# A change to a kernel

A Trainium2 kernel in Tile. Each change is traced through the code before it is run; then its result is given, and at the end why.

## The inputs

From the reference program:

~~~python
D_MODEL = 1024
BATCH = 1
SEQ = 1024
DEPTH = 1
CHUNK = 64
EPS = 1e-6
RWKV_HEAD = 64
RWKV_HEADS = 8
RWKV_WIDTH = RWKV_HEADS * RWKV_HEAD
DECAY_LORA = 64
ICLR_LORA = 64
GATE_LORA = 128
GN_EPS = 64e-5
MLSTM_HEADS = 4
MLSTM_DK = 64
MLSTM_DV = 128
MLSTM_QK = MLSTM_HEADS * MLSTM_DK
MLSTM_WIDTH = MLSTM_HEADS * MLSTM_DV
CONV_WIDTH = 4
GATE_SOFTCAP = 15.0
MIX_WIDTH = RWKV_WIDTH + MLSTM_WIDTH
RWKV_COLS = 3 * RWKV_WIDTH + DECAY_LORA + ICLR_LORA + GATE_LORA
MLSTM_COLS = 2 * MLSTM_QK + 2 * MLSTM_WIDTH + 2 * MLSTM_HEADS
IN_COLS = RWKV_COLS + MLSTM_COLS
N_GROUPS = 4
EXPERTS_PER_GROUP = 8
N_EXPERTS = N_GROUPS * EXPERTS_PER_GROUP
TOP_K = 2
D_EXPERT = 256
kernel_name = 'hybrid_rwkv7_mlstm_hmoe_block'
~~~

The reference program's inputs, by name, type and shape:

~~~text
x: float32 [1, 1024, 1024]
c: float32 [1, 1024]
ada_w: float32 [1, 1024, 6144]
ada_b: float32 [1, 6144]
mix_norm_w: float32 [1, 1024]
w_in: float32 [1, 1024, 3336]
rwkv_mu: float32 [1, 1792]
rwkv_w0: float32 [1, 512]
rwkv_w_up: float32 [1, 64, 512]
rwkv_a0: float32 [1, 512]
rwkv_a_up: float32 [1, 64, 512]
rwkv_g_up: float32 [1, 128, 512]
rwkv_k_k: float32 [1, 512]
rwkv_k_a: float32 [1, 512]
rwkv_r_k: float32 [1, 8, 64]
rwkv_gn_w: float32 [1, 512]
rwkv_gn_b: float32 [1, 512]
mlstm_conv_w: float32 [1, 4, 512]
mlstm_conv_b: float32 [1, 512]
mlstm_i_b: float32 [1, 4]
mlstm_f_b: float32 [1, 4]
mlstm_hn_w: float32 [1, 512]
w_out: float32 [1, 1024, 1024]
ffn_norm_w: float32 [1, 1024]
moe_w_group: float32 [1, 1024, 4]
moe_b_group: float32 [1, 4]
moe_w_router: float32 [1, 1024, 32]
moe_b_router: float32 [1, 32]
moe_w_gate: float32 [1, 32, 1024, 256]
moe_w_up: float32 [1, 32, 1024, 256]
moe_w_down: float32 [1, 32, 256, 1024]
final_norm_w: float32 [1024]
~~~

## The kernel

This version passes the check below. Parts that the changes do not touch are left out, as marked.

~~~python
from contextlib import ExitStack
import math
import concourse.bass as bass
import concourse.tile as tile
from concourse import mybir
from concourse._compat import with_exitstack
from concourse.masks import make_identity
F32 = mybir.dt.float32
F32R = mybir.dt.float32r
BF16 = mybir.dt.bfloat16
I32 = mybir.dt.int32
AF = mybir.ActivationFunctionType
ALU = mybir.AluOpType
AX = mybir.AxisListType
PSUM = bass.MemoryType.PSUM
DRAM = bass.MemoryType.DRAM
P = 128
D = 1024
S = 1024
KD = D // P
NT = S // P
T = 64
NC = S // T
SH = 512
CU = SH // T
# ... lines 26 to 29 left out
def f32(n):
    return max(4 * n, 256) / 2400.0
def f1(n):
    return n / 2400.0
LAT = dict(split=3.56, split2=1.5, fetch=4.0, job=1.5, prep0=2.5, prep1=3.06, prep2=11.15, v=0.11, lev1=1.06, lev2=0.35, lev3=1.09, lev4=0.9,
           s1=0.63, s2=0.85, s3=0.51, post1=12.11, post2=5.87, vcm=2.41, gates=20.0, d1=5.0, d2=2.14, d3=0.8, d4=13.0, solve=34.0,
# ... lines 36 to 40 left out
class Block:
    def __init__(self, ctx, tc, aps):
# ... lines 43 to 45 left out
        self.const = ctx.enter_context(tc.tile_pool(name="const", bufs=1))
        self.dram = ctx.enter_context(tc.tile_pool(name="dscr", bufs=1, space=DRAM))
        self.img = {}
        self.psum = ctx.enter_context(tc.tile_pool(name="psum", bufs=1, space=PSUM))
    def tp(self, shape=(P, 512)):
        return self.psum.tile(list(shape), F32, tag="tp", name="tp", bufs=3)
    def lane(self, j):
        return self.psum.tile([P, 512], F32, tag=f"lane{j}", name="lane", bufs=1)
# ... lines 54 to 56 left out
    def identity(self):
        self.ident = self.const.tile([P, P], F32, name="ident")
        make_identity(self.nc, self.ident)
    def constants(self):
# ... lines 61 to 63 left out
        with self.tc.tile_pool(name="ctmp", bufs=1, side="right") as tmp:
# ... lines 65 to 126 left out
    def silu_c(self, tmp):
        nc = self.nc
        pt = self.tp()
        nc.tensor.transpose(pt[:, :KD], self.crow, self.ident[:KD, :KD])
        ch = tmp.tile([P, 2, KD], F32, name="chalf")
        nc.vector.tensor_scalar(ch[:, 0], pt[:, :KD], 0.5, None, op0=ALU.mult)
        nc.scalar.activation(ch[:, 1], ch[:, 0], AF.Tanh)
        self.csil = self.const.tile([P, KD], F32, name="csil")
        nc.vector.scalar_tensor_tensor(self.csil, ch[:, 1], 1.0, ch[:, 0], op0=ALU.add, op1=ALU.mult)
    def columns(self, tmp):
# ... lines 137 to 139 left out
        pt = self.tp()
        nc.tensor.transpose(pt[:, :n], rows, self.ident[:n, :n])
# ... lines 142 to 160 left out
    def rsqrt(self, eng, pool, x, tag, bufs=2):
# ... lines 162 to 169 left out
    def ada_first(self, pool):
# ... lines 171 to 185 left out
        for q in range(4):
            with self.tc.high_priority(offset=20000):
                acc = pool.tile([P, 2, n], F32, tag="adq", name="ada_acc", bufs=3)
                for k in range(KD):
                    w = ws[8 * q + k]
                    cs = self.csil[:, k:k + 1]
                    if k < KV:
                        t = pool.tile([P, 2, n], F32, tag="adp", name="ada_p", bufs=3)
                        nc.scalar.activation(t, w, AF.Copy, scale=cs)
# ... lines 195 to 219 left out
    def ada_rest(self, pool):
# ... lines 221 to 240 left out
        pt = self.tp()
        nc.tensor.transpose(pt[0:32, 0:P], self.modc.rearrange("p q k -> p (q k)"), self.ident)
# ... lines 243 to 262 left out
    def h_first(self, hpool, pool, xs):
# ... lines 264 to 268 left out
        with self.tc.high_priority(offset=40000):
            nc.vector.tensor_scalar(s[:, 1], s[:, 0], 1.0 / D, 1e-6, op0=ALU.mult, op1=ALU.add)
            self.rsqrt(nc.vector, pool, s[:, 1], "xrs4", 1)
            for i, t in enumerate(xs):
                if i % 2:
                    nc.scalar.activation(t, t, AF.Copy, scale=s[:, 1, i:i + 1])
# ... lines 275 to 277 left out
        for k in range(KD):
            pt = self.tp()
            for j in range(4):
                nc.tensor.transpose(pt[:, j * P:(j + 1) * P], xs[j][:, k * P:(k + 1) * P], self.ident)
            nc.scalar.copy(xT[:, k], pt)
        self.h_tiles(hpool)
        def close(k):
            hi, lo = self.hT
            sc, bi = self.avm[:, k:k + 1], self.shm[:, k:k + 1]
            nc.scalar.activation(hi[:, k], xT[:, k], AF.Identity, bias=bi, scale=sc)
# ... lines 288 to 290 left out
    def h_second(self, hpool, pool):
# ... lines 292 to 302 left out
        for k in range(KD):
            pt = self.tp()
            for j in range(4):
                nc.tensor.transpose(pt[:, j * P:(j + 1) * P], xs[j][:, k * P:(k + 1) * P], self.ident)
            sc, bi = self.avm[:, k:k + 1], self.shm[:, k:k + 1]
            v = pool.tile([P, SH], F32, tag="hv", name="hv", bufs=1)
            nc.scalar.activation(hi[:, k], pt, AF.Identity, bias=bi, scale=sc)
# ... lines 310 to 313 left out
    def y_split(self, k, t, cs=slice(0, SH)):
        hi, lo = (x[:, k, cs] for x in self.hT)
        self.nc.scalar.copy(hi, t)
# ... lines 317 to 380 left out
    def split_w(self, raw, q, pool=None):
# ... lines 382 to 386 left out
        nc.scalar.copy(hi, raw)
        (nc.gpsimd if q else nc.vector).tensor_tensor(lo, raw, hi.bitcast(F32), op=ALU.subtract)
        return hi, lo
    def shift_out(self, ps, mu_i, out, h):
# ... lines 391 to 394 left out
        nc.scalar.activation(out, ps, AF.Copy, scale=omu)
# ... lines 396 to 417 left out
    def lora_gd(self, pool, h, ps):
        gd = pool.tile([P, SH], F32, tag="gd", name="gd", bufs=2)
        self.shift_out(ps, 13, gd, h)
        self.nc.scalar.activation(gd, gd, AF.Tanh, scale=0.5)
# ... lines 422 to 436 left out
    def add(self, gen, last=False):
# ... lines 438 to 481 left out
        job.at = b.weave.now + LAT['fetch']
# ... lines 483 to 531 left out
EL, OL = slice(0, T), slice(T, P)
# ... lines 533 to 543 left out
    def tile(self, name, shape, bufs=1, tag=None):
        return self.b.sp.tile([P] + list(shape), F32, tag=tag or name, name=name, bufs=bufs)
def ch(t):
# ... lines 547 to 594 left out
def unit_prep(u):
# ... lines 596 to 600 left out
    nc.scalar.activation(sq, k, AF.Square, scale=col['rwkv_k_k'][:, p:p + 1])
    yield 0, LAT['prep0']
    sw = tile("sw", [SH], bufs=1)
    aa = tile("aa", [SH], bufs=1)
    ps = self.tp()
    nc.tensor.matmul(ps, self.wa[EL, p * P:(p + 1) * P], wd[EL], start=True, stop=True)
    nc.scalar.activation(sw, ps, AF.Tanh, bias=half['rwkv_w0'][:, p:p + 1], scale=0.5)
    nc.vector.tensor_scalar(sw, sw, 0.5, 0.5, op0=ALU.mult, op1=ALU.add)
    ps = self.tp()
    nc.tensor.matmul(ps, self.wa[OL, p * P:(p + 1) * P], wd[OL], start=True, stop=True)
    nc.scalar.activation(aa, ps, AF.Tanh, bias=half['rwkv_a0'][:, p:p + 1], scale=0.5)
    pn = self.tp()
    for i in range(IU):
        nc.tensor.matmul(pn[:, 2 * i:2 * i + 2], sq[:, i * P:(i + 1) * P], self.headsel, start=True, stop=True)
    nrm = tile("nrm", [2 * IU], bufs=2)
    nc.vector.tensor_scalar(nrm, pn[:, 0:2 * IU], 1e-24, None, op0=ALU.max)
    self.rsqrt(nc.vector, self.sp, nrm, "nrs")
    cs = tile("cs", [SH], bufs=2)
    nc.vector.tensor_tensor_scan(cs, self.cmask, sw, 0.0, op0=ALU.mult, op1=ALU.add)
    Wp = tile("Wp", [CU, T + 1])
    nc.gpsimd.memset(Wp[:, :, 0:1], 1.0)
    Ei = tile("Ei", [SH], tag="sw", bufs=1)
    nc.scalar.activation(Wp[:, :, 1:], ch(cs), AF.Exp, scale=-EXPH)
    nc.scalar.activation(Ei, cs, AF.Exp, scale=EXPH)
    WT = tile("WT", [CU], bufs=2)
    nc.gpsimd.tensor_copy(WT, Wp[:, :, T])
    yield 2 * f32(512) + 0.8, LAT['prep1']
    pt = self.tp()
    for j in range(IU):
        for e, es in ((0, EL), (1, OL)):
            nc.tensor.matmul(pt[es, j * P:(j + 1) * P], nrm[:, 2 * j + e:2 * j + e + 1].to_broadcast([P, T]), self.ident,
                             start=True, stop=True)
    kk = tile("kk", [SH])
    nc.vector.scalar_tensor_tensor(kk, k, half['rwkv_k_k'][:, p:p + 1], pt, op0=ALU.mult, op1=ALU.mult)
    yield f32(512), 0
    yield lambda: u.jobs[1].done
    r = u.r
    AR = tile("AR", [CU, 2, T], bufs=2)
    nc.gpsimd.tensor_tensor(AR[:, :, 1, :], ch(r), Wp[:, :, 1:], op=ALU.mult)
    nc.vector.scalar_tensor_tensor(AR[:, :, 0, :], ch(kk), -2.0, Wp[:, :, 0:T], op0=ALU.mult, op1=ALU.mult)
    BK = tile("BK", [CU, 2, T])
    nc.vector.scalar_tensor_tensor(kk, aa, 1.0, kk, op0=ALU.add, op1=ALU.mult)
    nc.vector.tensor_scalar(aa, aa, half['rwkv_k_a'][:, p:p + 1], col['oka'][:, p:p + 1], op0=ALU.mult, op1=ALU.add)
    nc.vector.tensor_tensor(k, k, aa, op=ALU.mult)
    for e, es in ((0, EL), (1, OL)):
        (nc.gpsimd if e else nc.vector).tensor_tensor(BK[es, :, e, :], ch(kk[es]), ch(Ei[es]), op=ALU.mult)
        nc.vector.tensor_tensor(BK[es, :, 1 - e, :], ch(k[es]), ch(Ei[es]), op=ALU.mult)
    nc.vector.scalar_tensor_tensor(r, r, col['rwkv_r_k'][:, p:p + 1], k, op0=ALU.mult, op1=ALU.mult)
    yield 0, LAT['prep2']
    G = [tile(f"G{e}", [CU, P], bufs=2) for e in range(2)]
    mb = self.mask.rearrange("p a t -> p (a t)").unsqueeze(1).to_broadcast([P, 4, P])
    for c4 in range(CU // 4):
        for e, es in ((0, EL), (1, OL)):
            pt = self.tp()
            for j in range(4):
                c = c4 * 4 + j
                nc.tensor.matmul(pt[:, j * P:(j + 1) * P], BK[es, c].rearrange("p a t -> p (a t)"),
                                 AR[es, c].rearrange("p a t -> p (a t)"), start=True, stop=True)
            nc.vector.tensor_tensor(G[e][:, c4 * 4:c4 * 4 + 4, :], pt.rearrange("p (a t) -> p a t", t=P), mb,
                                    op=ALU.mult)
            yield f32(512), 0
    F = self.dram.tile([T, 2, CU, T], F32, tag="dF", name="dF", bufs=2)
    with self.tc.high_priority(offset=20000):
        for e, es in ((0, EL), (1, OL)):
            nc.sync.dma_start(F[:, e], G[e][es, :, 0:T])
    pn = self.tp()
    for i in range(IU):
        nc.tensor.matmul(pn[:, 2 * i:2 * i + 2], r[:, i * P:(i + 1) * P], self.headsel, start=True, stop=True)
    bon = tile("bon", [IU, 2], bufs=2)
    nc.vector.tensor_copy(bon.rearrange("p i e -> p (i e)"), pn[:, 0:2 * IU])
    yield 0.8, 0
    BKT = tile("BKT", [CU, P], bufs=2)
    for c4 in range(CU // 4):
        pt = self.tp()
        for j in range(4):
            nc.tensor.transpose(pt[:, j * P:(j + 1) * P], BK[:, c4 * 4 + j].rearrange("p a t -> p (a t)"), self.ident)
        nc.scalar.copy(BKT[:, c4 * 4:c4 * 4 + 4, :], pt.rearrange("p (a t) -> p a t", t=P))
        yield f32(512), 0
    u.G, u.AR, u.WT, u.BKT, u.bon, u.F = G, AR, WT, BKT, bon, F
def unit_rest(u):
    self, nc, p, h, tile, col = u.b, u.b.nc, u.p, u.h, u.tile, u.b.col
    G, bon = u.G, u.bon
    yield lambda: u.jobs[2].done
    v = u.v
    UV = [tile(f"UV{e}", [CU, T], bufs=2) for e in range(2)]
    bv = tile("bv", [IU, 2, T], bufs=2)
    for w0 in range(0, CU + 1, 4):
        nw = min(4, CU + 1 - w0)
        pt = self.tp((P, 4, 2, T))
        for j in range(nw):
            w = w0 + j
            nc.tensor.transpose(pt[:, j].rearrange("p a t -> p (a t)"), v[:, w * T:w * T + P], self.ident)
        ne = min(4, CU - w0)
        if ne > 0:
            nc.scalar.copy(UV[0][T:P, w0:w0 + ne, :], pt[T:P, 0:ne, 0, :])
        j0 = 1 if w0 == 0 else 0
        nc.scalar.copy(UV[1][0:T, w0 + j0 - 1:w0 + nw - 1, :], pt[0:T, j0:nw, 1, :])
        if ne > 0:
            i0 = w0 // 2
# ... lines 700 to 713 stand in the diff
    N16 = tile("N16", [16, 16])
    QP = 8 * CU
    RL = 2 * CU * T
    EC = 2 * CU
    for b in range(4):
        src = bass.AP(tensor=F.tensor, offset=F.offset + 16 * b * (RL + 1), ap=[[T, EC], [RL, 16], [1, 16]])
        nc.sync.dma_start(N16[b * EC:(b + 1) * EC], src)
    XD = tile("XD", [16, 2, 16])
    nc.gpsimd.memset(XD[0:QP, :, 0], 0.0)
    nc.gpsimd.memset(bass.AP(tensor=XD.tensor, offset=XD.offset, ap=[[XD.ap[0][0], QP], [33, 16]]), 1.0)
    tmp = tile("Xt", [16, 16])
    for i in range(14, -1, -1):
        n = 15 - i
        t = tmp[0:QP, 0:n, 0:n]
        nc.vector.tensor_tensor(t, N16[0:QP, i, i + 1:].unsqueeze(1).to_broadcast([QP, n, n]),
                                XD[0:QP, i + 1:, 0, i + 1:].rearrange("p j c -> p c j"), op=ALU.mult)
        nc.vector.tensor_reduce(XD[0:QP, i, 0, i + 1:], t, axis=AX.X, op=ALU.add)
    nc.gpsimd.tensor_copy(XD[0:QP, :, 1], XD[0:QP, :, 0].rearrange("p i j -> p j i"))
    X16 = tile("X16", [CU, 32])
    D16 = tile("D16", [CU, 32])
    RI = EC * 32
    im = self.img[u.no % 2]
    for b in range(4):
        dst = bass.AP(tensor=im.tensor, offset=im.offset + b * 32 * RI + 16 * (b % 2),
                      ap=[[32, EC], [RI, 32], [1, 16]])
        nc.sync.dma_start(dst, XD[b * EC:(b + 1) * EC].rearrange("p i x j -> p (i x) j"))
    for xd, t_ in ((1, D16), (0, X16)):
        nc.sync.dma_start(t_.rearrange("p c j -> p (c j)"),
                          bass.AP(tensor=im.tensor, offset=im.offset + xd * RI,
                                  ap=[[RI // 2, 2], [2 * RI, T], [1, RI // 2]]))
    u.X16, u.D16 = X16, D16
def unit_levels(u):
    self, nc, p, h, tile, col = u.b, u.b.nc, u.p, u.h, u.tile, u.b.col
    G, X16, D16 = u.G, u.X16, u.D16
    gsl = [slice(32 * g, 32 * g + 32) for g in range(4)]
    pt = self.tp((P, CU, 32))
    for c in range(CU):
        for g in range(4):
            bl = g % 2
            nc.tensor.matmul(pt[gsl[g], c, :], G[g // 2][gsl[g], c, bl * 32:bl * 32 + 32], D16[gsl[g], c, :],
                             start=True, stop=True, tile_position=(32 * g, 32 * g))
    X = tile("X", [CU, T], bufs=2)
    nc.gpsimd.memset(X, 0.0)
    T1 = tile("T1", [CU, 32])
    nc.vector.tensor_tensor(T1, pt, self.ll16.unsqueeze(1).to_broadcast([P, CU, 32]), op=ALU.mult)
    yield 1.0, LAT['lev1']
    pd = self.tp((P, CU, 32))
    for c in range(CU):
        for g in range(4):
            nc.tensor.matmul(pd[gsl[g], c, :], X16[gsl[g], c, :], T1[gsl[g], c, :], start=True, stop=True,
                             tile_position=(32 * g, 32 * g))
    D32 = tile("D32", [CU, 32])
    nc.vector.tensor_tensor(D32, pd, D16, op=ALU.add)
    for g in range(4):
        bl = g % 2
        nc.vector.transpose(X[gsl[g], :, 32 * bl:32 * bl + 32], D32[gsl[g]])
    yield 1.05, LAT['lev2']
    pt = self.tp((P, CU, 32))
    for c in range(CU):
        for e in range(2):
            o = e * T
            nc.tensor.matmul(pt[o + 32:o + 64, c, :], G[e][o:o + 32, c, 32:64], D32[o:o + 32, c, :],
                             start=True, stop=True, tile_position=(o, o + 32))
    T2 = tile("T2", [CU, 32], tag="T1")
    for e in range(2):
        o = e * T
        nc.scalar.copy(T2[o + 32:o + 64], pt[o + 32:o + 64])
    yield 0.4, LAT['lev3']
    pt = self.tp((P, CU, 32))
    for c in range(CU):
        for e in range(2):
            o = e * T
            nc.tensor.matmul(pt[o:o + 32, c, :], T2[o + 32:o + 64, c, :], X[o + 32:o + 64, c, 32:64],
                             start=True, stop=True, tile_position=(o + 32, o))
    for e in range(2):
        o = e * T
        nc.scalar.copy(X[o:o + 32, :, 32:64], pt[o:o + 32])
    yield 0.7, LAT['lev4']
    u.X = X
    gn = u.gn = tile("gn", [2, P], bufs=2)
    nc.sync.dma_start(gn[:, 0], bcast_rows(self.a['rwkv_gn_w'][:, p * P:(p + 1) * P], P))
# ... lines 795 to 801 stand in the diff
    else:
# ... lines 803 to 835 stand in the diff
            st = sn
        yield 0.44, LAT['s3']
    if h == 0:
        self.state[p] = st
    yv = py[:, :, 0:IU, :]
    sm = tile("gsm", [2, IU])
    nc.vector.tensor_reduce(sm, yv, axis=AX.X, op=ALU.add)
    nc.vector.tensor_scalar(sm, sm, -1.0 / T, None, op0=ALU.mult)
    nc.vector.tensor_tensor(Y.rearrange("p i e v -> p e i v"), yv, sm.unsqueeze(3).to_broadcast([P, 2, IU, T]), op=ALU.add)
    u.Y = Y
def unit_post(u):
    self, nc, p, h, tile, col = u.b, u.b.nc, u.p, u.h, u.tile, u.b.col
    Y, bv = u.Y, u.bv
    bs = slice(h * SH, h * SH + SH)
    gd = self.gd[h]
    G2 = 2 * IU
    Yf = Y.rearrange("p i e v -> p (i e) v")
    y2 = tile("y2", [G2, T])
    nc.scalar.activation(y2, Yf, AF.Square)
    vr = tile("gvr", [G2])
    nc.vector.tensor_reduce(vr, y2, axis=AX.X, op=ALU.add)
    nc.vector.tensor_scalar(vr, vr, 1.0 / T, 64e-5, op0=ALU.mult, op1=ALU.add)
    self.rsqrt(nc.vector, self.sp, vr, "nrs")
    nc.vector.tensor_tensor(Yf, Yf, vr.unsqueeze(2).to_broadcast([P, G2, T]), op=ALU.mult)
    Yw = Y.rearrange("p i e v -> p i (e v)")
    gn = u.gn
    gw = gn[:, 0].unsqueeze(1).to_broadcast([P, IU, P])
    gb = gn[:, 1].unsqueeze(1).to_broadcast([P, IU, P])
    bvw = bv.rearrange("p i e v -> p i (e v)")
    nc.gpsimd.tensor_tensor(bvw, bvw, gb, op=ALU.add)
    nc.vector.tensor_tensor(Yw, Yw, gw, op=ALU.mult)
    nc.vector.tensor_tensor(Yw, Yw, bvw, op=ALU.add)
    yield 0, LAT['post1']
    pg = self.tp()
    for j in range(IU):
        nc.tensor.matmul(pg[:, j * P:(j + 1) * P], gd[:, j * P:(j + 1) * P], self.gu[:, p * P:(p + 1) * P],
                         start=True, stop=True)
    nc.vector.tensor_tensor(Yw, Yw, pg.rearrange("p (a t) -> p a t", t=P), op=ALU.mult)
    yield f32(512), LAT['post2']
    pt = self.tp()
    for j in range(IU):
        nc.tensor.transpose(pt[:, j * P:(j + 1) * P], Yw[:, j, :], self.ident)
    yt = tile("yt", [SH], tag="y2")
    nc.scalar.copy(yt, pt)
    if u.no < 7:
        nc.sync.dma_start(self.yTd[p * P:(p + 1) * P, bs], yt)
    else:
        self.y_late = yt
    yield f32(512), 0
QCOL, VCOL, OCOL, GCOL = 1792, 2304, 2816, 3328
QOP = 1024
def mlstm_jobs(self, pool, h):
    nc = self.nc
    hs = slice(h * SH, (h + 1) * SH)
    def qk(j):
        def f(ps):
            cw, cb = self.half['mlstm_conv_w'], self.half['mlstm_conv_b']
            u3 = self.u3[:, j]
            o = pool.tile([P, SH], F32, tag="qko", name="qko", bufs=2)
            tap = lambda i: cw[:, i * 4 + j:i * 4 + j + 1]
            nc.scalar.activation(o, ps, AF.Identity, bias=cb[:, j:j + 1], scale=tap(3))
            for s in (1, 2, 3):
                nc.vector.scalar_tensor_tensor(o[:, s:], ps[:, 0:SH - s], tap(3 - s), o[:, s:],
                                               op0=ALU.mult, op1=ALU.add)
            if h == 0:
                nc.vector.tensor_copy(u3, ps[:, SH - 3:])
            else:
                for s in (1, 2, 3):
                    nc.vector.scalar_tensor_tensor(o[:, 0:s], u3[:, 3 - s:3], tap(3 - s), o[:, 0:s],
                                                   op0=ALU.mult, op1=ALU.add)
            sg = pool.tile([P, SH], F32, tag="qks", name="qks", bufs=1)
            nc.scalar.activation(sg, o, AF.Tanh)
            nc.vector.scalar_tensor_tensor(o, sg, 1.0, o, op0=ALU.add, op1=ALU.mult)
            nc.sync.dma_start(self.qod[j * P:(j + 1) * P, hs], o)
        return f
    def v(j):
        def f(ps):
            o = pool.tile([P, SH], F32, tag="qko", name="vcm", bufs=2)
            nc.scalar.copy(o, ps)
            yield 0, LAT['vcm']
            pt = self.tp()
            for i in range(4):
                nc.tensor.transpose(pt[:, i * P:(i + 1) * P], o[:, i * P:(i + 1) * P], self.ident)
            t = pool.tile([P, 4, P], F32, tag="qks", name="vtm", bufs=1)
            nc.scalar.copy(t, pt.rearrange("p (a d) -> p a d", d=P))
# ... lines 921 to 923 left out
    def o_(j):
        def f(ps):
            o = pool.tile([P, SH], F32, tag="qko", name="osg", bufs=2)
            hn = self.half['mlstm_hn_w'][:, j:j + 1]
            nc.scalar.activation(o, ps, AF.Tanh, scale=0.5)
# ... lines 929 to 952 left out
def mlstm_gates(self, pool, h):
    nc = self.nc
    gt = pool.tile([36, SH], F32, name="gt")
    def out(ps):
        nc.scalar.activation(gt, ps[0:36], AF.Tanh, bias=self.gb, scale=1.0 / 15.0)
# ... lines 958 to 964 left out
    nc.scalar.activation(u, gt[F], AF.Exp, scale=-15.0)
# ... lines 966 to 997 left out
    nc.scalar.activation(m, m, AF.Exp, scale=-1.0)
# ... lines 999 to 1002 left out
    pt = self.tp((P, 3, IU, 4))
    for q, src in enumerate((g, wk, m)):
        for i in range(IU):
            nc.tensor.transpose(pt[:, q, i, :], src[:, i, :], self.ident[0:4, 0:4])
# ... lines 1007 to 1011 left out
def mlstm_chunk(self, i, pool):
# ... lines 1013 to 1037 left out
    for e, es in ((0, EL), (1, OL)):
        ps = self.tp((P, 2, P))
        for a in range(2):
            nc.tensor.matmul(ps[:, a, :], k[es, a], q[es, a], start=True, stop=True)
# ... lines 1042 to 1045 left out
    for a in range(2):
        nc.tensor.transpose(ps[:, a].rearrange("p e t -> p (e t)"), k[:, a], self.ident)
# ... lines 1048 to 1055 left out
    for e, es in ((0, EL), (1, OL)):
        num = self.tp((P, 2, 129))
        for a in range(2):
            h = 2 * a + e
            nc.tensor.matmul(num[:, a, :], E[:, h, :], vt[:, h, :], start=True, stop=False)
            nc.tensor.matmul(num[:, a, :], qh[es, a], C[es, a, :], start=False, stop=True)
        y = pool.tile([P, 2, 129], F32, tag=f"mnv{e}", name="mnv", bufs=1)
        nc.scalar.copy(y, num)
        nv.append(y)
        yield 4 * f32(129), 0
    if i < NT - 1:
        pc = self.tp((P, 2, 129))
        for e, es in ((0, EL), (1, OL)):
            for a in range(2):
                nc.tensor.matmul(pc[es, a, :], kw[:, a, e, :], vt[:, 2 * a + e, :], start=True, stop=True)
        Cn = self.const.tile([P, 2, 129], F32, tag="mC", name="mC", bufs=2)
        for a in range(2):
            nc.vector.scalar_tensor_tensor(Cn[:, a], C[:, a], wiB[:, a, P - 1:P], pc[:, a], op0=ALU.mult, op1=ALU.add)
# ... lines 1074 to 1092 left out
    pt = self.tp((P, 4, P))
    for e in range(2):
        y = nv[e]
        for a in range(2):
            h = 2 * a + e
            nc.tensor.transpose(pt[:, h, :], y[:, a, 0:128], self.ident)
    yT = pool.tile([P, 4, P], F32, tag="myT", name="myT", bufs=1)
    nc.vector.tensor_tensor(yT, pt, og, op=ALU.mult)
# ... lines 1101 to 1107 left out
SL = 112
# ... lines 1109 to 1128 left out
def router_x(self, pool):
# ... lines 1130 to 1148 left out
    while xs:
        h, j, t = xs.pop(0)
        pt = self.tp()
        for i in range(4):
            nc.tensor.transpose(pt[:, i * P:(i + 1) * P], t[:, i, :], self.ident)
        xT = pool.tile([P, SH], F32, tag="lxt", name="lxt", bufs=2)
        nc.scalar.copy(xT, pt)
# ... lines 1156 to 1158 left out
def out_jobs(self, pool, h):
    nc = self.nc
    ahead = []
    def out(j):
        js = slice(j * P, (j + 1) * P)
        def f(ps):
# ... lines 1165 to 1181 left out
            for i in range(4):
                nc.tensor.transpose(pt[:, i * P:(i + 1) * P], o[:, i * P:(i + 1) * P], self.ident)
            xs = pool.tile([P, 4, P], F32, tag="qko" if h else "qks", name="x2", bufs=2 if h else 1)
            nc.scalar.copy(xs, pt.rearrange("p (i d) -> p i d", d=P))
# ... lines 1186 to 1206 left out
def out_setup(self, pool):
    nc = self.nc
    sel = pool.tile([4, 3, P], F32R, name="sel")
    for q in range(3):
        nc.vector.tensor_copy(sel[:, q], self.ident[0:4, q + 1:q + 2].to_broadcast([4, P]))
# ... lines 1212 to 1215 left out
    nc.scalar.copy(hi, raw)
    nc.vector.tensor_tensor(lo, raw, hi.bitcast(F32), op=ALU.subtract)
    yield 0, LAT['rows']
    for q, t in ((0, self.shf), (2, self.gf)):
        for b in range(2):
# ... lines 1221 to 1224 left out
            nc.scalar.copy(t[:, bs], pt)
# ... lines 1226 to 1230 left out
def route_setup(self, pool):
# ... lines 1232 to 1248 left out
    nc.vector.tensor_tensor(self.tris, self.tri, self.ident, op=ALU.subtract)
# ... lines 1250 to 1264 left out
def first_max(self, pool, v, n, tag):
# ... lines 1266 to 1269 left out
    nc.vector.tensor_reduce(m[:, 0], v, axis=AX.X, op=ALU.max)
    nc.vector.tensor_tensor(o, v, mb(0), op=ALU.is_equal)
    nc.vector.tensor_tensor(o, o, self.desc[:, 0:n].unsqueeze(1).to_broadcast([P, 4, n]), op=ALU.mult)
    nc.vector.tensor_reduce(m[:, 1], o, axis=AX.X, op=ALU.max)
    nc.vector.tensor_tensor(o, o, mb(1), op=ALU.is_equal)
    return m[:, 0], o
def route(self, h, pool):
# ... lines 1277 to 1280 left out
    nc.vector.tensor_reduce(rs, self.ss[:, h], axis=AX.X, op=ALU.add)
    nc.scalar.activation(rs, rs, AF.Sqrt, bias=self.eps[:, 0:1], scale=1.0 / D)
# ... lines 1283 to 1294 left out
    nc.vector.tensor_reduce(sel, t, axis=AX.X, op=ALU.add)
# ... lines 1296 to 1311 left out
    pr = self.psum.tile([P, 4, 32], F32, tag="ch", name="prk", bufs=1)
    for i in range(4):
        n = 4 * h + i
        for j in range(n):
            nc.tensor.matmul(pr[:, i], self.onesb, self.M[:, j], start=(j == 0), stop=False)
        nc.tensor.matmul(pr[:, i], self.tris, self.M[:, n], start=(n == 0), stop=True)
# ... lines 1318 to 1322 left out
    tt(rk.rearrange("p (i k) e -> p i k e", k=2), O2, pr.unsqueeze(2).to_broadcast([P, 4, 2, 32]), op=ALU.mult)
    nc.vector.tensor_reduce(rank, rk, axis=AX.X, op=ALU.add)
    R = pool.tile([P, 8, P], F32R, tag="rR", name="rR", bufs=1)[:, :, 0:SL]
    for q in range(0, 8, 4):
        tt(R[:, q:q + 4], self.slot.unsqueeze(1).to_broadcast([P, 4, SL]), rank[:, q:q + 4].unsqueeze(2).to_broadcast([P, 4, SL]), op=ALU.is_equal)
    yield 0.05 * (16 * h + 10), LAT['e4']
    pt = self.tp()
    for q in range(8):
        nc.tensor.matmul(pt[0:SL, 0:32], R[:, q, :], OT.rearrange("p i k e -> p (i k) e")[:, q], start=(q == 0), stop=(q == 7))
# ... lines 1332 to 1335 left out
    nc.vector.tensor_reduce(c(0), ex, axis=AX.X, op=ALU.add)
# ... lines 1337 to 1346 left out
    def weights():
        pt = self.tp((P, 2, 32))[0:SL]
        for q in range(8):
            nc.tensor.matmul(pt, R[:, q, :].bitcast(F32), OW[:, q], start=(q == 0), stop=(q == 7))
# ... lines 1351 to 1360 left out
    nc.vector.tensor_reduce(pf, rk, axis=AX.X, op=ALU.add)
# ... lines 1362 to 1365 left out
def moe_counts(self):
    nc, c = self.nc, self.const
    pr = self.psum.tile([P, 32], F32, tag="ch", name="pcnt", bufs=1)
    for j in range(NT):
        nc.tensor.matmul(pr, self.onesb, self.M[:, j, :], start=(j == 0), stop=(j == NT - 1))
    self.cnt = c.tile([P, 32], F32, name="cnt")
    nc.vector.tensor_copy(self.cnt, pr)
# ... lines 1373 to 1390 left out
def moe_split(self, e, qs, engs=None):
# ... lines 1392 to 1394 left out
    for n, q in enumerate(qs):
        src = (a, b)[q // 2][:, 2 * (q % 2):2 * (q % 2) + 2].rearrange("p k f -> p (k f)")
        h, l = (self.ms.tile([P, D], F32R, tag="w" + v, name="w" + v, bufs=HB) for v in "hl")
        nc.scalar.copy(h, src)
# ... lines 1399 to 1408 left out
def moe_turn(self, t, n):
    pt = self.tp((P, n, P))[:, :, 0:SL]
    for j in range(n):
        self.nc.tensor.transpose(pt[:, j, :], t[:, j * P:(j + 1) * P], self.ident[0:SL, 0:SL])
    return pt
def moe_turn_x(self, xt, h):
    pt = self.tp((P, 4, P))[:, :, 0:SL]
    v = xt[:, h * 512:h * 512 + 512].rearrange("s (k p w) -> s k w p", w=2, p=P)
    for j in range(4):
        self.nc.tensor.transpose(pt[:, j, :], v[:, j // 2, j % 2], self.ident[0:SL, 0:SL])
    return pt
def pair(self, pool, tag, n, bufs=1):
    return tuple(pool.tile([P, n, P], F32R, tag=tag + v, name=tag + v, bufs=bufs)[:, :, 0:SL] for v in "hl")
def high(self, hl, src, bs=slice(None)):
    self.nc.scalar.copy(hl[0][:, bs], src)
# ... lines 1424 to 1438 left out
def moe_act(self, pool, act):
    a = pool.tile([P, 2, SL], F32, tag="a", name="a", bufs=2)
    self.nc.scalar.copy(a, moe_turn(self, act, 2))
    return a
def moe_down(self, a, e):
    d = self.slots[e % len(self.slots)][2]
    y = self.psum.tile([P, 2, 512], F32, tag="y", name="yd", bufs=1)[0:SL]
# ... lines 1446 to 1449 left out
def moe_y(self, pool, py, cw, ys=None):
# ... lines 1451 to 1457 left out
def moe_ysplit(self, ys, n, eng):
    nc = self.nc
    h, l = (self.ms.tile([P, D], F32R, tag="w" + v, name="w" + v, bufs=HB)[0:SL] for v in "hl")
    for b in range(D // n):
        bs = slice(b * n, b * n + n)
        nc.scalar.copy(h[:, bs], ys[:, bs])
# ... lines 1464 to 1468 left out
def moe_start(self):
# ... lines 1470 to 1472 left out
    for j in range(3):
        t = self.ms.tile([P, D], F32, name=f"xt{j}")[0:SL]
        nc.scalar.copy(t, self.rrow[0:SL, 0, 0, 3:4].to_broadcast([SL, D]))
# ... lines 1476 to 1535 left out
    py = self.moe_down(a, 31)
# ... lines 1537 to 1564 left out
def final_sum(self, yl, k, j, ps=None):
    i, b = k // 2, k % 2
    if ps is None:
        q = k % 6
        ps = self.tp() if q < 3 else self.lane(q - 4) if q > 3 else self.psum.tile([P, 512], F32, tag="ch", name="fs", bufs=1)
# ... lines 1570 to 1586 left out
def final_scale(self, i):
# ... lines 1588 to 1590 left out
    nc.scalar.activation(s[:, 1:2], s[:, 0:1], AF.Sqrt, bias=self.eps[:, 0:1], scale=1.0 / D)
def final_out(self, i):
# ... lines 1593 to 1597 left out
    else:
        nc.scalar.activation(x, x, AF.Copy, scale=s)
        nc.gpsimd.tensor_tensor(x, x, self.fw, op=ALU.mult)
    nc.sync.dma_start(self.a['out'].rearrange("b s d -> (b s) d")[i * P:(i + 1) * P, :], x)
def overflow(self, pool, last):
# ... lines 1603 to 1607 left out
    one = pool.tile([P, 32], F32, name="ov1")
    nc.vector.memset(one, 1.0)
    inc = pool.tile([P, 32], F32, name="inc")
    nc.vector.tensor_tensor_scan(inc, one, nov, 0.0, op0=ALU.mult, op1=ALU.add)
# ... lines 1612 to 1630 left out
    with tc.For_i(0, nt, 1):
# ... lines 1632 to 1644 left out
        nc.vector.tensor_reduce(c(0), m, axis=AX.X, op=ALU.add)
        nc.vector.tensor_tensor(m, m, nov, op=ALU.mult)
        nc.vector.tensor_reduce(c(1), m, axis=AX.X, op=ALU.add)
# ... lines 1648 to 1652 left out
        nc.vector.tensor_reduce(c(4), m, axis=AX.X, op=ALU.add)
# ... lines 1654 to 1692 left out
def build(ctx, tc, aps):
# ... lines 1694 to 1705 left out
    with tc.tile_pool(name="st", bufs=1, reuse_waits="tile") as st:
        b.identity()
        b.columns_load(st, True)
        b.columns_load(st, False)
        xs = [b.load_x(st, i, 4) for i in range(4)]
        ada = b.ada_first(st)
        parts = []
        for q in range(4):
            next(ada)
            for j in range(EN[q], EN[q + 1]):
                pool = (st, None)[j < 2]
                parts.append([b.split_w(r, i, pool) for i, r in enumerate(b.fetch_w(b.a['w_in'], EARLY[j], P, pool))])
        b.silu_c(st)
        b.constants()
        b.h_first(hp, st, xs)
        b.columns(st)
        py = b.psum.tile([P, 2, 512], F32, tag="y", name="pe", bufs=1)
# ... lines 1723 to 1737 left out
    if True:
# ... lines 1739 to 1761 left out
        def misc():
            b.images(sp)
            with tc.tile_pool(name="g0", bufs=1, **right) as pool:
                yield 'gates'
                yield from mlstm_gates(b, pool, 0)
            with tc.tile_pool(name="ad", bufs=1, **right) as pool:
                yield 'ada'
                yield from b.ada_rest(pool)
            with tc.tile_pool(name="lx", bufs=1, **right) as pool:
                yield 'rx'
                yield from router_x(b, pool)
            with tc.tile_pool(name="h1", bufs=1, **right) as pool:
                yield 'h'
                yield from b.h_second(hp, pool)
            with tc.tile_pool(name="at0", bufs=1, **right) as pool:
# ... lines 1777 to 1781 left out
            with tc.tile_pool(name="g1", bufs=1, **right) as pool:
# ... lines 1783 to 1785 left out
            with tc.tile_pool(name="at1", bufs=1, **right) as pool:
# ... lines 1787 to 1808 left out
        def routes():
# ... lines 1810 to 1818 left out
            with tc.tile_pool(name="ob", bufs=1, reuse_waits="tile") as ob:
# ... lines 1820 to 1846 left out
        with left:
            with tc.tile_pool(name="me", bufs=1, reuse_waits="tile") as me:
# ... lines 1849 to 1879 left out
~~~

## The check

Each version is built for the chip and then run in the instruction-level simulator with its race detector on. The run must end, and the outputs must be finite and agree with the reference within bounds. A version can fail by a data race, a semaphore race, a deadlock, NaN or inf, wrong values, a read of memory that it has not written, or a refusal by the build. The simulator fills memory that was never written with NaN and refuses most reads of bytes that still belong to an earlier tile. Tile gives a tile its slot at its first write; tiles of one tag take their slots in the order in which the code first writes them, while other ready work may be reordered; a deadlock over slots is found when the kernel is built.

## Change 1, to the kernel above

~~~diff
--- before.py
+++ after.py
@@ -700,14 +700,7 @@
             nc.vector.tensor_tensor(bv[:, i0:i0 + 2], pt[:, 1:4:2],
                                     bon[:, i0:i0 + 2].unsqueeze(3).to_broadcast([P, 2, 2, T]), op=ALU.mult)
         yield nw * f32(P), LAT['v']
-    AV = tile("AV", [CU, T], bufs=2)
-    pt = self.tp((P, CU, T))
-    for c in range(CU):
-        nc.tensor.matmul(pt[EL, c, :], G[0][OL, c, 0:T], UV[0][OL, c, :], start=True, stop=True)
-        nc.tensor.matmul(pt[OL, c, :], G[1][EL, c, 0:T], UV[1][EL, c, :], start=True, stop=True)
-    nc.scalar.copy(AV, pt)
-    yield 16 * f32(64), 0
-    u.UV, u.bv, u.AV = UV, bv, AV
+    u.UV, u.bv = UV, bv
 def unit_solve(u):
     self, nc, p, h, tile, col = u.b, u.b.nc, u.p, u.h, u.tile, u.b.col
     F = u.F
@@ -795,7 +788,7 @@
     nc.sync.dma_start(gn[:, 1], bcast_rows(self.a['rwkv_gn_b'][:, p * P:(p + 1) * P], P))
 def unit_scan(u):
     self, nc, p, h, tile, col = u.b, u.b.nc, u.p, u.h, u.tile, u.b.col
-    G, AR, WT, BKT, UV, AV, X = u.G, u.AR, u.WT, u.BKT, u.UV, u.AV, u.X
+    G, AR, WT, BKT, UV, X = u.G, u.AR, u.WT, u.BKT, u.UV, u.X
     if h == 0:
         st = tile("st", [T], bufs=3)
         nc.gpsimd.memset(st, 0.0)
@@ -803,33 +796,34 @@
         st = self.state[p]
     Y = tile("Y", [IU, 2, T], bufs=2)
     py = self.psum.tile([P, 2, 8, T], F32, tag="y", name="py", bufs=1)
+    cc = self.psum.tile([P, 3, T], F32, tag="ch", name="cc", bufs=1)
     for c in range(CU):
         o = (c % 2) * T
         i = c // 2
         last = h == 1 and c == CU - 1
-        pc = self.psum.tile([P, T], F32, tag="ch", name="pr", bufs=1)
-        nc.tensor.matmul(pc[EL], AR[EL, c, 0, :], st[EL], start=True, stop=True)
-        nc.tensor.matmul(pc[OL], AR[OL, c, 0, :], st[OL], start=True, stop=True)
+        pc, pu, pp = (cc[:, j] for j in range(3))
+        nc.tensor.matmul(pc[EL], G[0][OL, c, 0:T], UV[0][OL, c, :], start=True, stop=False)
+        nc.tensor.matmul(pc[OL], G[1][EL, c, 0:T], UV[1][EL, c, :], start=True, stop=False)
+        nc.tensor.matmul(pc[EL], AR[EL, c, 0, :], st[EL], start=False, stop=True)
+        nc.tensor.matmul(pc[OL], AR[OL, c, 0, :], st[OL], start=False, stop=True)
         R = tile("R", [T], bufs=2)
-        nc.vector.tensor_tensor(R, pc, AV[:, c, :], op=ALU.add)
+        nc.scalar.copy(R, pc)
         for e, es in ((0, EL), (1, OL)):
             nc.tensor.matmul(py[o:o + T, e, i, :], AR[es, c, 1, :], st[es], start=True, stop=False)
         if not last:
-            sW = tile("sW", [T], bufs=2)
-            nc.gpsimd.tensor_scalar(sW, st, WT[:, c:c + 1], None, op0=ALU.mult)
-        yield 0.44, LAT['s1']
-        pu = self.psum.tile([P, T], F32, tag="ch", name="pu", bufs=1)
+            for es in (EL, OL):
+                nc.tensor.matmul(pp[es], self.ident[es, es], st[es], start=True, stop=False)
+        yield 0.8, LAT['s1']
         nc.tensor.matmul(pu[EL], X[EL, c, :], R[EL], start=True, stop=True)
         nc.tensor.matmul(pu[OL], X[OL, c, :], R[OL], start=True, stop=True)
-        nc.vector.tensor_copy(UV[0][EL, c, :], pu[EL])
-        nc.vector.tensor_copy(UV[1][OL, c, :], pu[OL])
+        nc.scalar.copy(UV[0][EL, c, :], pu[EL])
+        nc.scalar.copy(UV[1][OL, c, :], pu[OL])
         yield 0.22, LAT['s2']
         if not last:
-            pp = self.psum.tile([P, T], F32, tag="ch", name="pp", bufs=1)
-            nc.tensor.matmul(pp[EL], BKT[:, c, 0:T], UV[0][:, c, :], start=True, stop=True)
-            nc.tensor.matmul(pp[OL], BKT[:, c, T:P], UV[1][:, c, :], start=True, stop=True)
+            nc.tensor.matmul(pp[EL], BKT[:, c, 0:T], UV[0][:, c, :], start=False, stop=True)
+            nc.tensor.matmul(pp[OL], BKT[:, c, T:P], UV[1][:, c, :], start=False, stop=True)
             sn = tile("st", [T], bufs=3) if c < CU - 1 else tile(f"stf{p}", [T])
-            nc.vector.scalar_tensor_tensor(sn, pp, WT[:, c:c + 1], sW, op0=ALU.mult, op1=ALU.add)
+            nc.scalar.activation(sn, pp, AF.Copy, scale=WT[:, c:c + 1])
         for e, es in ((0, EL), (1, OL)):
             nc.tensor.matmul(py[o:o + T, e, i, :], G[e][:, c, T:P], UV[e][:, c, :], start=False, stop=True)
         if not (h == 1 and c == CU - 1):
~~~

### Trace

1. The diff by hunk:
   - `unit_rest` loses `AV`, its `tp` PSUM tile, 16 matmuls, the ScalarE copy and one yield. `u.AV` goes too.
   - `unit_scan` no longer unpacks `u.AV`.
   - One PSUM tile `cc` of [P, 3, T], tag "ch", replaces the per-chunk tiles `pr`, `pu` and `pp`. Columns 0-63 are `pc`, 64-127 `pu`, 128-191 `pp`.
   - The G·UV product is accumulated into `pc` ahead of AR·st. `R` becomes a ScalarE copy.
   - `sW` goes. An identity matmul opens `pp` with the state, the BKT matmuls follow with `start=False`, and a ScalarE Copy scales by `WT`.
   - The `UV` copies move from VectorE to ScalarE.

2. Removed names. Does a printed line still read `AV` or `sW`? The `AV` unpack and its add are both replaced, and the only use of `sW` was in the replaced `scalar_tensor_tensor`. `UV[0][OL]` and `UV[1][EL]`, read by the new `pc` matmuls, are written in `unit_rest` by `nc.scalar.copy(UV[0][T:P, ...])` and `nc.scalar.copy(UV[1][0:T, ...])` for all chunks. With CU = 8, w0 = 0, 4 gives chunks 0-7 for `UV[0]`. For `UV[1]`, w0 = 0 writes 0-2, w0 = 4 writes 3-6 and w0 = 8 writes 7. All are written, so this closes.

3. Operands. `self.ident[es, es]` for OL is rows 64-127 by columns 64-127, a 64×64 identity on the same partitions as `st[OL]`. `nc.scalar.activation(sn, pp, AF.Copy, scale=WT[:, c:c + 1])` reads fp32 PSUM and takes a [P, 1] scale, which the engine accepts. ScalarE may read PSUM. Legal as printed.

4. Algebra intended. Before: sn = pp·W + st·W. After: sn = (st + pp)·W. These are equal if `pp` really holds st plus the BKT product. R = AR·st + G·UV in both versions.

5. Space. `cc` takes 3 × 64 × 4 = 768 bytes per partition, inside one 2048-byte bank, as the padded `pr`, `pu` and `pp` each did. `AV` and `sW` free SBUF. Nothing grows.

6. Slot "ch". `cc` is now held for a whole scan, across yields, while `prk`, `pcnt` and `fs` share the one slot. Could these wait in a ring? A route tile emitted amid a scan waits for `cc` to be released. The printed scan lines read nothing from route. The weaving lines are left out; no cycle appears in what is printed.

7. Cross-engine access to the bank. ScalarE reads `pc` while TensorE next writes `pp` in the same bank. `cc` is one tensor, and Tile serialises same-bank pairs of different engines within a tensor. This closes.

8. TensorE against TensorE. `pc[EL]` is first written from `G[0][OL]`, row tile 64, then from `AR[EL]`, row tile 0. Likewise `pc[OL]` is written from rows 0-63 and then rows 64-127. The Trainium skill's PSUM page says different row tiles may not access one bank × quadrant at the same time, and that software must keep them apart. Queue order alone does not do so. The removed `AV` code crossed rows too, but its two outputs lay in different quadrants. In passing `py`, e = 0 and e = 1 go to different banks, since [2, 8, 64] fp32 is 2048 bytes per e. So a bank conflict is possible here; whether the detector tracks it between two matmuls is not shown.

9. Written bits for `pc`. Does each `start=True` leave a proper group? For c = 0, `pc[EL]` starts in quadrants 0 and 1, clearing the bank's bits there and setting columns 0-63. `pc[OL]` starts in quadrants 2 and 3. The AR matmuls with `start=False` find the bits set and add. `pc` is right, apart from step 8.

10. Written bits for `pp`. The sequence in one chunk on quadrants 0 and 1:
    - `nc.tensor.matmul(pp[es], self.ident[es, es], st[es], start=True, stop=False)` clears the bank and sets columns 128-191. `pp` holds st and its group stays open.
    - `nc.tensor.matmul(pu[EL], X[EL, c, :], R[EL], start=True, stop=True)` is a new start in the same bank × quadrants. The skill's PSUM page states that such a start clears the bits of the whole 2 KiB bank on the quadrants written, whichever columns the matmul writes. The bits of 128-191 are now clear; the data stay.
    - `nc.tensor.matmul(pp[EL], BKT[:, c, 0:T], UV[0][:, c, :], start=False, stop=True)` finds clear bits, so it overwrites.

    Quadrants 2 and 3 go the same way through `pu[OL]`. Can the `pu` start come before the identity matmul? `pu` follows it in code on one in-order engine, and needs `R`, hence the `pc` read. If the scheduler did hoist it, the bits would survive, but both touch the one tensor `cc`, and nothing printed moves `pu` earlier.

11. Effect by trips. At h = 0, c = 0, st is zero from the memset, so the loss does not show and sn = W·BKT·UV is right. At c = 1, st is nonzero, but sn becomes W·BKT·UV alone, without W·st. From c = 2 `pc` and `py` read a state that holds only the previous chunk. At c = 4 the contributions of chunks 0-2 are gone. At c = 7 of h = 0, `stf{p}` hands this truncated state to h = 1, where at c = 0 the carried state is dropped again. At c = 7 of h = 1 `pp` is skipped.

12. Does `py` suffer likewise? Its tile is separate; one group per bank × quadrant is opened and closed in each chunk before the next opens there. c = 0 uses o = 0, c = 1 uses o = 64. It closes.

13. Finiteness. Every operand written is finite and the overwrite leaves finite sums; the normalisation has its 64e-5. So the values stay finite but lose state.

14. Weighing. The lost `pp` seed occurs in every chunk with `not last` and needs no particular timing. The row-tile overlap of step 8 would be met earlier if the detector tracks it, but that is only possible. Forecast: the run should end with finite outputs that disagree with the reference, because the start on `pu` cancels the open group on `pp`.

Verdict before the run: it gives wrong values (chance of passing: 6 in 100).

### Result

The version failed with a data race.

~~~text
PsumBankConflict: PSUM bank conflict (core 0): PE WRITE(cc_1473) and the earlier PE WRITE(cc_1473) both use PSUM bank 7, partitions 0-31, and nothing orders them: the earlier instruction is PE instruction #530 and engine PE is only synchronized with PE instructions through #501. PSUM collision: two Tensor Engine matmuls from different row tiles (stationary operands at SBUF partitions 64 and 0, tiling mode 64x64) write the same PSUM bank quadrant (partitions 0-63 and 0-63) without ordering. The PE array runs different row tiles of one tiling mode concurrently; on trn2 this is NRT error 1004 (PSUM_COLLISION) at 4 or more fp32 columns per matmul and silently wrong sums at 1-2 columns.
Prior Instruction I-1474 :  PE Matmult out=[dt.float32@cc_1473_set:[[192, 64], [1, 64]]] in=[dt.float32@UV0_892_set+32768:[[512, 64], [1, 64]], dt.float32@G0_843_set+65536:[[1024, 64], [1, 64]]] start_tensor_calc=True stop_tensor_calc=False tile_size=(64, 64) tile_position=(64, 0) 
Current Instruction I-1476 :  PE Matmult out=[dt.float32@cc_1473_set:[[192, 64], [1, 64]]] in=[dt.float32@st_1469_set:[[64, 64], [1, 64]], dt.float32@AR_707_set:[[1024, 64], [1, 64]]] start_tensor_calc=False stop_tensor_calc=True tile_size=(64, 64) tile_position=(0, 0) 
~~~

## Trying a fix

Step 8 found it: I-1474 writes `cc_1473` from row tile 64 (`G[0][OL]`), I-1476 from row tile 0 (`AR[EL]`), in bank 7, unordered; `pc[OL]` mirrors this. The repair must avoid crossed row tiles. Step 10's `pp` loss needs mending too: seed after `pu`.

~~~diff
--- before.py
+++ after.py
@@ -684,4 +684,6 @@
     v = u.v
     UV = [tile(f"UV{e}", [CU, T], bufs=2) for e in range(2)]
+    nc.vector.memset(UV[0][EL], 0.0)
+    nc.vector.memset(UV[1][OL], 0.0)
     bv = tile("bv", [IU, 2, T], bufs=2)
     for w0 in range(0, CU + 1, 4):
@@ -803,6 +805,6 @@
         last = h == 1 and c == CU - 1
         pc, pu, pp = (cc[:, j] for j in range(3))
-        nc.tensor.matmul(pc[EL], G[0][OL, c, 0:T], UV[0][OL, c, :], start=True, stop=False)
-        nc.tensor.matmul(pc[OL], G[1][EL, c, 0:T], UV[1][EL, c, :], start=True, stop=False)
+        nc.tensor.matmul(pc[EL], G[0][:, c, 0:T], UV[0][:, c, :], start=True, stop=False)
+        nc.tensor.matmul(pc[OL], G[1][:, c, 0:T], UV[1][:, c, :], start=True, stop=False)
         nc.tensor.matmul(pc[EL], AR[EL, c, 0, :], st[EL], start=False, stop=True)
         nc.tensor.matmul(pc[OL], AR[OL, c, 0, :], st[OL], start=False, stop=True)
@@ -811,7 +813,4 @@
         for e, es in ((0, EL), (1, OL)):
             nc.tensor.matmul(py[o:o + T, e, i, :], AR[es, c, 1, :], st[es], start=True, stop=False)
-        if not last:
-            for es in (EL, OL):
-                nc.tensor.matmul(pp[es], self.ident[es, es], st[es], start=True, stop=False)
         yield 0.8, LAT['s1']
         nc.tensor.matmul(pu[EL], X[EL, c, :], R[EL], start=True, stop=True)
@@ -821,4 +820,6 @@
         yield 0.22, LAT['s2']
         if not last:
+            for es in (EL, OL):
+                nc.tensor.matmul(pp[es], self.ident[es, es], st[es], start=True, stop=False)
             nc.tensor.matmul(pp[EL], BKT[:, c, 0:T], UV[0][:, c, :], start=False, stop=True)
             nc.tensor.matmul(pp[OL], BKT[:, c, T:P], UV[1][:, c, :], start=False, stop=True)
~~~

The G·UV products now span all 128 rows, with the unsolved half of `UV` zero, so `pc` mixes full and 64-row tiles just as passing `py` does. The seed follows the ScalarE reads of `pu`; same-bank serialising keeps its start behind `pu`, and the next `pc` start behind the read of `pp`. No space is added. Remaining risks are the detector's view of mixed modes, the early memsets and left-out lines. Chance of passing: 85 in 100.

The patched version passed the check.

The pass bears out full-row products with zeroed `UV` halves together with the later seed; it does not prove either hunk alone, and the patched version was not run on a chip. The patch cures the crossed row tiles and keeps the shared `cc`. It gives up seeding `pp` before `pu` and adds two memsets. "The repair must avoid crossed row tiles" is too strong: ordering the two writes or separating their banks would also serve.

## Why change 1 failed

The Trainium skill's PSUM page decides the case: two different row tiles of one tiling mode must not write one bank × quadrant at the same time, and software has to keep them apart. Accumulating into one output is no exception. Before the change, `AV` took its two row tiles into different quadrants, and AR·st went to a separate tile, the sum being taken on VectorE. A chip would be harmed too: each matmul here writes 64 fp32 columns, and the page measured the error at four or more.

The trace in hindsight. Step 8 reached the pair, but stopped at "whether the detector tracks it between two matmuls is not shown", and step 14 called it "only possible". The pair already stands at c = 0, with only one `pc[OL]` matmul between and no printed wait, so the race could stop the run before any output was compared. The forecast of wrong values put the fault of step 10 first.

The second fault, in step 10, follows from the PSUM page, but no run showed it alone. The patched version keeps `cc` and opens `pp` only after the ScalarE copies have read `pu`. The start on `pu` therefore no longer falls between the seed and the BKT product. The start on `pp` does clear the bits of `pu`, but leaves its data, and nothing more is added to `pu` in that chunk.

To carry over. When a change brings two products into one PSUM bank × quadrant, in one accumulation or in separate columns, compare the start partitions of both pairs of operands: different row tiles of one tiling mode can collide there unless something orders them, whatever the start and stop flags.
